# A change to a kernel

A Trainium2 kernel in Tile. Each change is traced through the code before it is run; then its result is given, and at the end why.

## The inputs

From the reference program:

~~~python
D_MODEL = 1024
BATCH = 1
SEQ = 512
DEPTH = 2
GRID_W = 64
CTX_LEN = 256
N_MIXERS = 3
N_HEADS = 16
N_KV_HEADS = 4
HEAD_DIM = 64
Q_PER_KV = N_HEADS // N_KV_HEADS
WINDOW = 128
ATTN_BLOCK = 128
ATTN_SCALE = HEAD_DIM ** -0.5
ROPE_BASE = 10000.0
ROPE_FREQS = HEAD_DIM // 4
CHUNK = 128
GMLP_WIDTH = D_MODEL
GMLP_GROUPS = 8
GMLP_GROUP_DIM = GMLP_WIDTH // GMLP_GROUPS
CONV_WIDTH = 3
N_EXPERTS = 16
N_EXPERT_GROUPS = 4
EXPERTS_PER_GROUP = N_EXPERTS // N_EXPERT_GROUPS
TOP_K = 2
D_EXPERT = 512
MOE_BLOCK = 128
ALPHA = (2 * DEPTH) ** 0.25
BETA = (8 * DEPTH) ** -0.25
LN_EPS = 1e-5
kernel_name = "hybrid_dit_interleaved_moe"
_drawn_inputs = setup_inputs
def setup_inputs(seed: int = 0) -> dict:
    key = jax.random.key(seed)
    keys = jax.random.split(key, 32)
    kgen = (keys[i] for i in range(32))
    D = D_MODEL
    def nrm(shape, scale):
        return jax.random.normal(next(kgen), shape, jnp.float32) * scale
    n_a = len(range(0, DEPTH, N_MIXERS))
    n_b = len(range(1, DEPTH, N_MIXERS))
    n_c = len(range(2, DEPTH, N_MIXERS))
    qkv_width = (N_HEADS + 2 * N_KV_HEADS) * HEAD_DIM
    return {
        "x": nrm((BATCH, SEQ, D), 1.0),
        "c": nrm((BATCH, D), 1.0),
        "ctx": nrm((BATCH, CTX_LEN, D), 1.0),
        "c_ctx": nrm((D,), 1.0),
        "w_mod": nrm((DEPTH, D, 6 * D), 0.5 * D ** -0.5),
        "b_mod": nrm((DEPTH, 6 * D), 0.02),
        "ln1_g": 1.0 + nrm((DEPTH, D), 0.02),
        "ln1_b": nrm((DEPTH, D), 0.02),
        "ln2_g": 1.0 + nrm((DEPTH, D), 0.02),
        "ln2_b": nrm((DEPTH, D), 0.02),
        "router_w": nrm((D, N_EXPERTS), D ** -0.5),
        "router_bias": nrm((N_EXPERTS,), 0.01),
        "moe_w1": nrm((DEPTH, N_EXPERTS, D, D_EXPERT), D ** -0.5),
        "moe_w3": nrm((DEPTH, N_EXPERTS, D, D_EXPERT), D ** -0.5),
        "moe_w2": nrm((DEPTH, N_EXPERTS, D_EXPERT, D), BETA * D_EXPERT ** -0.5),
        "a_w_qkv": nrm((n_a, D, qkv_width), D ** -0.5),
        "a_w_o": nrm((n_a, N_HEADS * HEAD_DIM, D), BETA * (N_HEADS * HEAD_DIM) ** -0.5),
        "a_sink": nrm((n_a, N_HEADS), 0.5),
        "b_w_in": nrm((n_b, D, 2 * GMLP_WIDTH), D ** -0.5),
        "b_b_in": nrm((n_b, 2 * GMLP_WIDTH), 0.02),
        "b_ln_g": 1.0 + nrm((n_b, GMLP_WIDTH), 0.02),
        "b_ln_b": nrm((n_b, GMLP_WIDTH), 0.02),
        "b_w_s": nrm((n_b, GMLP_GROUPS, CHUNK, CHUNK), 0.5 * CHUNK ** -0.5),
        "b_b_s": 1.0 + nrm((n_b, CHUNK, GMLP_GROUPS), 0.02),
        "b_w_out": nrm((n_b, GMLP_WIDTH, D), BETA * GMLP_WIDTH ** -0.5),
        "c_w_in": nrm((n_c, D, 3 * D), D ** -0.5),
        "c_w_conv": nrm((n_c, CONV_WIDTH, D), CONV_WIDTH ** -0.5),
        "c_w_out": nrm((n_c, D, D), BETA * D ** -0.5),
    }
def setup_inputs(seed=0):
    import zlib
    import numpy as np
    out = dict(_drawn_inputs(seed))
    spreads = {}
    factors = {'ctx': 5.907,
     'b_mod': 3.123,
     'a_sink': 64.0,
     'b_b_in': 8.0,
     'b_ln_g': 64.0,
     'b_ln_b': 64.0,
     'b_b_s': 38.935,
     'router_bias': 2.708}
    for name, (base, spread) in spreads.items():
        noise = np.random.default_rng([zlib.crc32(name.encode()), seed]).standard_normal(out[name].shape)
        drawn = base * np.exp(spread * noise) if base else spread * noise
        out[name] = jnp.asarray(drawn.astype(out[name].dtype))
    for name, factor in factors.items():
        out[name] = (out[name] * factor).astype(out[name].dtype)
    return out
~~~

## The kernel

This version passes the check below. Parts that the changes do not touch are left out, as marked.

~~~python
import math
from contextlib import ExitStack, contextmanager
import concourse.bass as bass
import concourse.tile as tile
from concourse import mybir
from concourse._compat import with_exitstack
F32 = mybir.dt.float32
F32R = mybir.dt.float32r
BF = mybir.dt.bfloat16
I32 = mybir.dt.int32
AF = mybir.ActivationFunctionType
OP = mybir.AluOpType
AX = mybir.AxisListType
ALPHA = 4.0 ** 0.25
EPS = 1e-5
D = 1024
T = 512
NT = 4
E = 16
NEG = -1.0e30
OOB = 16384.0
NS, NP, NU = 28, 12, 8
LOOK = 25
VIS = ([(-1, 64), (-1, 64), (4, 96), (0, 128), (8, 64), (5, 96), (6, 96), (9, 64), (7, 96), (1, 128), (10, 64), (11, 64),
# ... lines 25 to 27 left out
NOV = 10
NR = E - 2
def units_of(l):
    r, row = [], NOV * 128
    for v, (_, cap) in enumerate(VIS[l]):
        o = 0
        while o < cap:
            left = min(cap - o, 128 - row % 128)
            n = max(m for m in (128, 64, 32) if m <= left)
            r.append((v, o, n, row))
            o, row = o + n, row + n
    assert row % 128 == 0 and [u[2] for u in r[-2:]] == [64, 64]
    return r, row
UNITS = [units_of(l)[0] for l in range(2)]
ZR = [units_of(l)[1] - 128 for l in range(2)]
C_ID, C_COS, C_SIN, C_T16, C_PAIR, C_MISC, C_CAP, C_KEEP = 0, 128, 384, 640, 896, 912, 944, 1072
C_MP, C_MN, C_IOTA, C_TRI, C_SEL, C_SELX, C_END = 1072, 1200, 1328, 1456, 1584, 1712, 1840
def make_consts():
# ... lines 46 to 57 left out
    sgn = np.tile(np.concatenate([-np.ones(16), np.ones(16)]), 2)[None, :]
# ... lines 59 to 71 left out
    for l in range(2):
# ... lines 73 to 76 left out
        for v, (r, n) in enumerate(VIS[l]):
            k = NR + v if r < 0 else r
            cap[k], base[k] = n, first[v]
        a[:, C_CAP + 64 * l:C_CAP + 64 * l + E] = cap
# ... lines 81 to 83 left out
def hybrid_kernel(ctx: ExitStack, tc: tile.TileContext, A, out):
    nc = tc.nc
    V, SC, PE, GP, SP = nc.vector, nc.scalar, nc.tensor, nc.gpsimd, nc.sync
    cst = ctx.enter_context(tc.tile_pool(name="cst", bufs=1))
    S = ctx.enter_context(tc.tile_pool(name="s", bufs=NS))
    XP = ctx.enter_context(tc.tile_pool(name="xp", bufs=6))
    sm = ctx.enter_context(tc.tile_pool(name="sm", bufs=1))
    ps = ctx.enter_context(tc.tile_pool(name="ps", bufs=2, space=bass.MemoryType.PSUM))
    dr = ctx.enter_context(tc.tile_pool(name="dr", bufs=1, space=bass.MemoryType.DRAM))
    pass
    uid = [0]
    def nid():
        uid[0] += 1
        return uid[0]
    def slot(shape, dt=F32, nm="s"):
        return S.tile(shape, dt, name=f"{nm}{nid()}", tag="s")
    def xslot(shape, dt=F32, nm="x"):
        return XP.tile(shape, dt, name=f"{nm}{nid()}", tag="x")
    def pslot():
        return PP[0].tile([128, 640], F32, name=f"P{nid()}", tag="P")
    def hslot(shape, dt=F32, nm="h"):
        return PP[0].tile(shape, dt, name=f"{nm}{nid()}", tag="h")
    def uslot(shape, dt=F32, nm="u"):
        return PP[0].tile(shape, dt, name=f"{nm}{nid()}", tag="u")
    def psA():
        return ps.tile([128, 1024], F32, name=f"pa{nid()}", tag="A", bufs=2)
    def psB():
        return ps.tile([128, 512], F32, name=f"pb{nid()}", tag="B", bufs=2)
    def psT(dt=F32):
        return ps.tile([128, 512], dt, name=f"pt{nid()}", tag="T", bufs=2)
    def small(shape, dt=F32, nm="m", bufs=2):
        return sm.tile(shape, dt, name=f"{nm}_{nid()}", tag=nm, bufs=bufs)
    def tt2(shape, dt=F32, nm="t"):
        return sm.tile(shape, dt, name=f"{nm}_{nid()}", tag="t2", bufs=9)
    pieces = [("mod", 0, j) for j in range(16)]
    pieces += [("cT", 0), ("cT", 1)] + [("qkv", j) for j in range(4)]
    pieces += [("xT", j) for j in range(4)]
    pieces += [("qkv", j) for j in range(4, 12)]
    pieces += [("mt", 0, j) for j in range(16, 48)]
    for j in range(48):
        pieces += [("mt", 1, j)]
        if 20 <= j < 20 + 2 * NOV and j % 2:
            pieces += [("zero", (j - 20) // 2)]
    pieces += [("wo", j) for j in range(8)]
    def moe_pieces(l):
        r, us = [], UNITS[l]
        def use(v, js):
            r.extend(p for p in [("moe", l, v, j) for j in js] if p not in r)
        for i, (v, o, n, row) in enumerate(us):
            use(v, range(8))
            if i:
                use(us[i - 1][0], range(8, 12))
            if i == 1:
                use(v, range(8, 12))
        use(us[-1][0], range(8, 12))
        return r
    pieces += moe_pieces(0)
    pieces += [("winv", j) for j in range(8)] + [("winu", j) for j in range(8)]
    pieces += [("ws",)] + [("wout", j) for j in range(8)]
    pieces += moe_pieces(1)
    pos = {p: i for i, p in enumerate(pieces)}
    KSPLIT = ("qkv", "wo", "winv", "winu", "wout")
    raws, pairs, wdma = {}, {}, [None]
    issued, nsplit = [0], [0]
    LS, LR = [4], [8]
    limit = [pos["moe", 0, 2, 0]]
    regs = {}
    def issue(n):
        while issued[0] < min(n, limit[0]):
            p = pieces[issued[0]]
            if p[0] == "moe" and p[2] > 1:
                raws[p] = slot([128, 1024], F32, "ring")
                fetch(p[1], VIS[p[1]][p[2]][0], p[3], raws[p])
                issued[0] += 1
                continue
            if p[0] == "zero":
                with tc.issue_after(wdma[0].ins):
                    SP.dma_start(ydr[p[1] * 128:(p[1] + 1) * 128, :].rearrange("p (a b) -> p a b", b=128),
                                 zero[:, None, :].to_broadcast([128, D // 128, 128]))
                issued[0] += 1
                continue
            src = A[p[0]]
            for q in (p[1], NR + p[2], p[3]) if p[0] == "moe" else p[1:]:
                src = src[q]
            t = slot([128, 1024], F32, "raw")
            wdma[0] = SP.dma_start(t, src)
            raws[p] = t
            issued[0] += 1
    why = "an expert's number, and a count of blocks that the number of tokens bounds"
    def fetch(l, r, j, t):
        if (l, r) not in regs:
            regs[l, r] = nc.values_load(RT[l]["int"][0:1, r:r + 1], engines=[mybir.EngineType.SP], min_val=0,
                                        max_val=E - 1, skip_runtime_bounds_check_because=why)
        SP.dma_start(t, A["moe"][l, bass.ds(regs[l, r], 1), j].rearrange("a p n -> (a p) n"))
    def split(src):
        hi = slot([128, 1024], F32R, "wh")
        lo = slot([128, 1024], F32R, "wl")
        SC.copy(hi, src)
        V.tensor_sub(lo, src, hi.bitcast(F32))
        return hi, lo
    def ensure_split(n):
        while nsplit[0] < min(n, limit[0]):
            p = pieces[nsplit[0]]
            if p[0] not in KSPLIT:
                if p[0] == "zero":
                    issue(nsplit[0] + 1)
                elif nsplit[0] not in used:
                    return
            else:
                issue(nsplit[0] + 1)
                pairs[p] = split(raws[p])
            nsplit[0] += 1
    used = set()
    def raw(*p):
        i = pos[p]
        used.add(i)
        issue(i + 1)
        return raws[p]
    def hl(*p):
        ensure_split(pos[p] + 1)
        return pairs[p]
    def adv(*p):
        i = pos[p]
        issue(i + 1 + LR[0])
        ensure_split(i + 1 + LS[0])
        issue(i + 1 + LS[0] + LR[0])
    zero = cst.tile([128, 128], F32, name="zero")
    GP.memset(zero, 0.0)
    cols = cst.tile([128, 328], F32, name="cols")
    SP.dma_start(cols, A["cols"])
# ... lines 214 to 221 left out
    cc = cst.tile([128, C_KEEP], F32, name="cc")
    SP.dma_start(cc, A["consts"][:, :C_KEEP])
    issue(10)
    sinkv = cst.tile([128, 16], F32, name="sinkv")
    SP.dma_start(sinkv, A["sink"].to_broadcast([128, 16]))
    rb = cst.tile([128, 16], F32, name="rb")
    SP.dma_start(rb, A["rbias"].to_broadcast([128, 16]))
    onesf = cst.tile([128, 128], F32, name="onesf")
    GP.memset(onesf, 1.0)
    idf = cc[:, C_ID:C_ID + 128]
    cs = cst.tile([128, 8, 32], F32, name="cs")
    SC.activation(cs[:, :, 0:16], cvec[:, 0:8, None].to_broadcast([128, 8, 16]), AF.Silu)
    SC.activation(cs[:, :, 16:32], cvec[:, 8:16, None].to_broadcast([128, 8, 16]), AF.Silu)
    sel2 = cst.tile([128, 2], F32R, name="sel2")
    V.tensor_copy(sel2[:, 0:1], ct[:, C_SEL - C_KEEP:C_SEL - C_KEEP + 1])
    V.tensor_copy(sel2[:, 1:2], ct[:, C_SELX - C_KEEP:C_SELX - C_KEEP + 1])
    idr = cst.tile([128, 128], F32R, name="idr")
    V.tensor_copy(idr, idf)
    idb = cst.tile([128, 128], BF, name="idb")
    V.tensor_copy(idb, idf)
    mk = cst.tile([128, 2, 128], BF, name="mk")
    V.tensor_copy(mk.rearrange("p a b -> p (a b)"), ct[:, C_MP - C_KEEP:C_MP - C_KEEP + 256])
    iotab = cst.tile([128, 128], BF, name="iotab")
    V.tensor_copy(iotab, ct[:, C_IOTA - C_KEEP:C_IOTA - C_KEEP + 128])
    trib = cst.tile([128, 128], BF, name="trib")
    V.tensor_copy(trib, ct[:, C_TRI - C_KEEP:C_TRI - C_KEEP + 128])
    onesb = cst.tile([128, 128], BF, name="onesb")
    V.memset(onesb, 1.0)
    selr = cst.tile([128, 128], F32R, name="selr")
    V.tensor_copy(selr, ct[:, C_SEL - C_KEEP:C_SEL - C_KEEP + 128])
    nsink = cst.tile([128, 16], F32, name="nsink")
    V.tensor_scalar(nsink, sinkv, -1.0, None, op0=OP.mult)
    aux = cst.tile([128, 4, 4], BF, name="aux")
    GP.memset(aux, 0.0)
    V.tensor_copy(aux[:, :, 0], cc[:, C_MISC:C_MISC + 1].to_broadcast([128, 4]))
    V.tensor_copy(aux[:, :, 1], cc[:, C_MISC + 1:C_MISC + 5])
    GP.memset(aux[:, :, 2], 1.0)
    mdr = dr.tile([8, D], F32, name="mdr")
    hdr = dr.tile([T, D], F32, name="hdr")
    ydr = dr.tile([max(ZR) + 1, D], F32, name="ydr")
    for z in ZR:
        SP.dma_start(ydr[z:z + 1, :].rearrange("o (a b) -> (o a) b", b=128), zero[0:8, :])
    mcol = cst.tile([128, 16, 2], F32, name="mcol")
    mv = [cst.tile([128, 48], F32, name=f"mv{l}") for l in range(2)]
    gacc = {}
    def gemv(j):
        w = raw("mod", 0, j)
        if j % 4 == 0:
            gacc[0] = psB()
        p = gacc[0]
        c0 = (j // 2 % 2) * 256
        for k in range(4):
            PE.matmul(p[32 * k:32 * k + 32, c0:c0 + 256], cs[:, (j % 2) * 4 + k, :], w[:, k * 256:(k + 1) * 256],
                      start=(j % 2 == 0), stop=(j % 2 == 1), skip_group_check=True)
        adv("mod", 0, j)
        if j % 4 < 3:
            return
        n = j // 4
        ph = tt2([128, 512], F32R, "gph")
        pl = tt2([128, 512], F32R, "gpl")
        SC.copy(ph, p)
        V.tensor_sub(pl, p, ph.bitcast(F32))
        q = psT()
        for c in range(4):
            PE.matmul(q[:, 2 * c:2 * c + 2], ph[:, c * 128:(c + 1) * 128], sel2, start=(c == 0), stop=False,
                      skip_group_check=True)
            PE.matmul(q[:, 2 * c:2 * c + 2], pl[:, c * 128:(c + 1) * 128], sel2, start=False, stop=True,
                      skip_group_check=True)
        m = mcol[:, n * 4:n * 4 + 4, :]
        V.tensor_tensor(m, q[:, 0:8].rearrange("p (c t) -> p c t", t=2),
                        bcol[:, 0, n * 4:n * 4 + 4, None].to_broadcast([128, 4, 2]), op=OP.add)
        if n >= 2:
            V.tensor_scalar(m, m, 1.0, None, op0=OP.add)
    def gemt(l, j):
        w = raw("mt", l, j)
        if (j % 4 != 3 if l else j % 2):
            V.scalar_tensor_tensor(w, w, 1.0, srow[0], op0=OP.mult, op1=OP.mult, accum_out=mv[l][:, j:j + 1])
        else:
            GP.tensor_mul(w, w, srow[0])
            SC.activation(w, w, AF.Identity, accum_out=mv[l][:, j:j + 1])
        adv("mt", l, j)
        if j % 8 < 7:
            return
        i = j // 8
        m = mv[l][:, i * 8:i * 8 + 8]
        V.tensor_add(m, m, bcol[:, l, i * 8:i * 8 + 8])
        if i in (1, 4):
            V.tensor_scalar(m, m, 1.0, None, op0=OP.add)
        if i >= 2:
            q = psT()
            PE.transpose(q[0:8, 0:128], m, idf)
            r = tt2([8, 128], F32, "gr")
            SC.copy(r, q[0:8, 0:128])
            SC.dma_start(mdr[l * 4 + i - 2].rearrange("(a b) -> a b", b=128), r)
    def load_row(ap, nm="row", alloc=slot, q=SC):
        t = alloc([128, D], F32, nm)
        q.dma_start(t, ap.to_broadcast([128, D]))
        return t
    LS[0], LR[0] = 4, 14
    srow = []
    for j in range(16):
        gemv(j)
        if j == 11:
            srow.append(load_row(A["crow"], q=SP))
            SC.activation(srow[0], srow[0], AF.Silu)
    def hsplit(src, hi, lo, k, col, n):
        g, b = mcol[:, 8 + k, col:col + 1], mcol[:, k, col:col + 1]
        tmp = tt2([128, 512], F32, "ht")[:, :n]
        V.tensor_scalar(tmp, src, g, b, op0=OP.mult, op1=OP.add)
        SC.activation(hi, src, AF.Identity, bias=b, scale=g)
        V.tensor_sub(lo, tmp, hi.bitcast(F32))
    cT, hT = {}, {}
    att = ExitStack()
    PP = [att.enter_context(tc.tile_pool(name="ph", bufs=8))]
    for a in range(2):
        cr = raw("cT", a)
        hi, lo = slot([128, 4, 256], F32R, "cTh"), slot([128, 4, 256], F32R, "cTl")
        for k in range(4):
            hsplit(cr[:, k * 256:(k + 1) * 256], hi[:, k, :], lo[:, k, :], a * 4 + k, 1, 256)
            cT[a * 4 + k] = (hi[:, k, :], lo[:, k, :])
        adv("cT", a)
    for j in range(4):
        hl("qkv", j)
    for a in range(4):
        xr = raw("xT", a)
        hi, lo = hslot([128, 2, 512], F32R, "hTh"), hslot([128, 2, 512], F32R, "hTl")
        for k in range(2):
            hsplit(xr[:, k * 512:(k + 1) * 512], hi[:, k, :], lo[:, k, :], a * 2 + k, 0, 512)
            hT[a * 2 + k] = (hi[:, k, :], lo[:, k, :])
        issue(pos["xT", a] + 1 + LR[0])
    def proj(p, h, i, w, c):
        r = slice(i * 128, (i + 1) * 128)
        for j in range(4):
            wh, wl = hl(w, 4 * c + j)
            for kk in range(2):
                k = 2 * j + kk
                hh, hlo = h[k]
                o = slice(kk * 512, kk * 512 + 512)
                PE.matmul(p, hh[:, r], wh[:, o], start=(k == 0), stop=False)
                PE.matmul(p, hh[:, r], wl[:, o], start=False, stop=False)
                PE.matmul(p, hlo[:, r], wh[:, o], start=False, stop=(k == 7))
    def rope(p, t, nh):
# ... lines 364 to 383 left out
    def flush():
        while todo:
            todo.pop(0)()
    def kv_unit(i):
        p = psB()
        proj(p, hT if i < 4 else cT, i % 4, "qkv", 0)
        flush()
        if i < 4:
            kr = rope(p[:, :256], i, 4)
        else:
            kr = tt2([128, 512], F32, "rp1")[:, :256]
            V.tensor_copy(kr, p[:, 0:256])
        SC.copy(Vt[i // 3][:, i % 3, :], p[:, 256:512])
        kv_ = kr.rearrange("p (g d) -> p g d", d=64)[:, :, None, :].to_broadcast([128, 4, 2, 64])
        kh = tt2([128, 4, 2, 64], F32R, "kh")
        kl = tt2([128, 4, 2, 64], F32R, "kl")
        SC.copy(kh, kv_)
        V.tensor_tensor(kl, kv_, kh.bitcast(F32), op=OP.subtract)
        def tail():
            for s, src in ((0, kh), (1, kl)):
                pt = psT(F32R)
                for g in range(4):
                    PE.transpose(pt[:, g * 128:(g + 1) * 128], src[:, g].rearrange("p a d -> p (a d)"), idr)
                pv = pt.bitcast(F32).rearrange("p (g n) -> p g n", g=4)
                cp = SC.copy if s == 0 else V.tensor_copy
                if i < 4:
                    for b in range(2):
                        cp(kT[s][b][:, :, i * 128:(i + 1) * 128], pv[:, 2 * b:2 * b + 2])
                else:
                    cp(kTc[s][:, :, (i - 4) * 128:(i - 3) * 128], pv)
        todo.append(tail)
    LS[0], LR[0] = 4, 5
    for i in (4, 5, 0, 1, 2, 3):
        kv_unit(i)
    nmod = [16]
    def gem(n):
        for _ in range(n):
            if nmod[0] < 96:
                gemt(nmod[0] // 48, nmod[0] % 48)
                nmod[0] += 1
    def q_unit(c, t):
        p = psB()
        proj(p, hT, t, "qkv", 1 + c)
        flush()
        qr = rope(p, t, 8).rearrange("p (h d) -> p h d", d=64)
        qbs = []
        for s in range(2):
            qb = tt2([128, 4, 2, 64], F32R, "qb")
            SC.copy(qb[:, :, 0, :], qr[:, s * 4:s * 4 + 4])
            V.tensor_tensor(qb[:, :, 1, :], qr[:, s * 4:s * 4 + 4], qb[:, :, 0, :].bitcast(F32), op=OP.subtract)
            qbs.append(qb)
        qT[c, t] = slot([128, 8, 128], F32R, "qT")
        def tail():
            for s in range(2):
                pt = psT(F32R)
                for h in range(4):
                    PE.transpose(pt[:, h * 128:(h + 1) * 128], qbs[s][:, h].rearrange("p a d -> p (a d)"), idr)
                (SC.copy if s == 0 else V.tensor_copy)(qT[c, t][:, s * 4:s * 4 + 4, :],
                                                       pt.bitcast(F32).rearrange("p (g n) -> p g n", g=4))
        todo.append(tail)
    for c in range(2):
        adv("qkv", 4 * (c + 1) - 1)
        for t in range(4):
            q_unit(c, t)
            gem(4)
    flush()
    OT = {}
    LR[0] = 6
    def att_unit(t, p, prev):
        lo, hi = max(t - 1, 0), min(t + 2, 4)
        n = (hi - lo) * 128
        base = 512 - n
        tot = n + 256
        P = {}
        nm = small([128, 8], F32, "nm")
        sums = small([128, 8], F32, "sums")
        pv = att_pv(*prev) if prev else iter(())
        for j in range(8):
            g = p * 2 + j // 4
            q = qT[p, t][:, j, :]
            s2 = psA()
            PE.matmul(s2[:, base:512], q, kT[0][g // 2][:, g % 2, lo * 128:hi * 128], start=True, stop=False)
            PE.matmul(s2[:, base:512], q, kT[1][g // 2][:, g % 2, lo * 128:hi * 128], start=False, stop=False)
            PE.matmul(s2[:, 512:768], q, kTc[0][:, g, :], start=True, stop=False)
            PE.matmul(s2[:, 512:768], q, kTc[1][:, g, :], start=False, stop=True)
            if t > 0:
                PE.matmul(s2[:, base:base + 128], idb, mk[:, 0, :], start=False, stop=(t == 3))
            if t < 3:
                PE.matmul(s2[:, 384:512], idb, mk[:, 1, :], start=False, stop=True)
            reg = s2[:, base:768]
            P[j] = pslot()[:, :tot]
            V.tensor_scalar(P[j], reg, -0.125, nsink[:, p * 8 + j:p * 8 + j + 1], op0=OP.mult, op1=OP.min,
                            accum_out=nm[:, j:j + 1])
            SC.activation(P[j], P[j], AF.Exp, bias=nm[:, j:j + 1], scale=-1.0, accum_out=sums[:, j:j + 1])
            next(pv, None)
        es = small([128, 8], F32, "es")
        V.tensor_add(es, sinkv[:, p * 8:p * 8 + 8], nm)
        SC.activation(es, es, AF.Exp)
        V.tensor_add(es, sums, es)
        V.reciprocal(es, es)
        for _ in pv:
            pass
        return P, list(range(lo, hi)) + [4, 5], es
    def after(i, b, c=mybir.DependencyClass.NoSync):
        tc.add_manual_dep(i.ins, b.ins.name, mybir.DependencyInfo(
            c, mybir.DependencyReason.DATA), reason="order")
    def together(m, ready):
        after(m, ready, mybir.DependencyClass.Sync)
    def att_pv(t, p, P, kbs, es):
        po = psB()
        dg = [tt2([128, 4, 128], F32, "dg") for _ in range(2)]
        for a in range(2):
            gd = GP.tensor_tensor(dg[a], idf[:, None, :].to_broadcast([128, 4, 128]),
                                  es[:, a * 4:a * 4 + 4, None].to_broadcast([128, 4, 128]), op=OP.mult)
        nb = len(kbs)
        late = []
        for i, kb in enumerate(kbs):
# ... lines 501 to 508 left out
            def mm(i=i, kb=kb, tl=tl, cp=cp):
                m = []
                with tc.high_priority():
                    for a in range(2):
                        g = 2 * p + a
                        m.append(PE.matmul(po[a * 64:(a + 1) * 64, :], Vt[kb // 3][:, kb % 3, g * 64:(g + 1) * 64],
                                           tl[:, a, :], start=(i == 0), stop=(i == nb - 1), skip_group_check=True))
                together(m[0], cp)
# ... lines 517 to 533 left out
    PP[0] = att.enter_context(tc.tile_pool(name="pp", bufs=NP))
    prev = None
    for t in range(4):
        for p in range(2):
            cur = att_unit(t, p, prev)
            prev = (t, p) + cur
            gem(6)
    for _ in att_pv(*prev):
        pass
    gem(96)
    att.close()
    PP[0] = ctx.enter_context(tc.tile_pool(name="pu", bufs=NU))
    def ln_stats(z, w):
        st = small([128, 2, 6], F32, w + "st")
        for i in range(2):
            V.bn_stats(st[:, i, :], z[:, i * 512:(i + 1) * 512])
        return ln_rstd(st, w)
    def ln_rstd(st, w):
        mv = small([128, 2], F32, w + "mv")
        V.bn_aggr(mv, st)
        v = small([128, 3], F32, w + "nv")
        V.tensor_scalar(v[:, 0:1], mv[:, 1:2], EPS, None, op0=OP.add)
        y = newton([v[:, i:i + 1] for i in range(3)], w)
        nmr = small([128, 1], F32, w + "nm")
        V.scalar_tensor_tensor(nmr, mv[:, 0:1], -1.0, y, op0=OP.mult, op1=OP.mult)
        return y, nmr
    @contextmanager
    def in_order(*engines):
        traced = nc.cur_bb.bb.instructions
        n = len(traced)
        yield
        before = {}
        for i in traced[n:]:
            for e in engines:
                if i.engine == e.engine:
                    if e in before:
                        tc.add_manual_dep(i, before[e].name, mybir.DependencyInfo(
                            mybir.DependencyClass.NoSync, mybir.DependencyReason.DATA), reason="order")
                    before[e] = i
    def last_norm(l, X, py, gf):
        R = RT[l]
# ... lines 575 to 581 left out
        def rows(t, u, y):
            for n in range(2):
                PE.matmul(o[t][n], R["oT"][n * 64:n * 64 + 64, u, t * 128:(t + 1) * 128], y[n * 64:n * 64 + 64, :],
                          start=(u == 0), stop=(u == 1))
        for t in range(4):
            rows(t, 0, R["yp"])
        def add(t, n):
            ns = slice(n * 512, n * 512 + 512)
            V.scalar_tensor_tensor(X[t][:, ns], o[t][n], 1.0, X[t][:, ns], op0=OP.mult, op1=OP.add,
                                   accum_out=s[:, t, n:n + 1])
        def mean(t):
            V.tensor_scalar(nmu[:, t:t + 1], s[:, t, 0:1], s[:, t, 1:2], -1.0 / D, op0=OP.add, op1=OP.mult)
            for n in range(2):
                j = tt2([128, 512], F32, "sq")
                SC.activation(j, X[t][:, n * 512:n * 512 + 512], AF.Square, bias=nmu[:, t:t + 1],
                              accum_out=q[:, t, n:n + 1])
        def var(t):
            w = v[t // 2][:, 0, t % 2:t % 2 + 1]
            V.tensor_scalar(w, q[:, t, 0:1], q[:, t, 1:2], 1.0 / D, op0=OP.add, op1=OP.mult)
            V.tensor_scalar(w, w, EPS, None, op0=OP.add)
        def norm(i):
            var(2 * i)
            var(2 * i + 1)
            y = newton([v[i][:, k] for k in range(3)], "x", 2)
            nmr = small([128, 2], F32, "xm")
            V.tensor_mul(nmr, nmu[:, 2 * i:2 * i + 2], y)
            return y, nmr
# ... lines 609 to 618 left out
    def newton(v, w, n=1):
# ... lines 620 to 626 left out
        for i in range(3):
            if n == 1:
                V.scalar_tensor_tensor(u, y, v[i], y, op0=OP.mult, op1=OP.mult)
            else:
                V.tensor_mul(u, y, y)
                V.tensor_mul(u, u, v[i])
# ... lines 633 to 635 left out
    RT = {}
    NG = [ZR[l] // 128 + 1 - NOV for l in range(2)]
    def ln1_rows(l):
        ga = load_row(mdr[l * 4:l * 4 + 1, :], alloc=uslot)
        g1 = load_row(A["ln1_g"][l:l + 1, :], alloc=uslot)
        b1 = load_row(A["ln1_b"][l:l + 1, :], alloc=uslot)
        SC.mul(g1, g1, ALPHA)
        SC.mul(b1, b1, ALPHA)
# ... lines 644 to 656 left out
        R = {}
# ... lines 658 to 661 left out
        V.tensor_copy(R["be"], q[:, 0:16])
# ... lines 663 to 682 left out
        def logits():
            pt = psT()
            for k in range(4):
                PE.transpose(pt[:, k * 128:(k + 1) * 128], x[:, n * 512 + k * 128:n * 512 + (k + 1) * 128], idf)
            zt = tt2([128, 512], F32, "zt")
            SC.copy(zt, pt)
            for k in range(4):
                PE.matmul(lg[:, t * 16:(t + 1) * 16], zt[:, k * 128:(k + 1) * 128], RT[l]["rwg"][:, n * 4 + k, :],
                          start=(t + n + k == 0), stop=(n + k == 4), skip_group_check=True)
        return logits
    def route(l, s):
        R = RT[l]
# ... lines 695 to 698 left out
        def order(v, n, r, a, b):
            vj = v[:, :, None, :].to_broadcast([128, n, 4, 4])
            vi = v[:, :, :, None].to_broadcast([128, n, 4, 4])
            V.tensor_tensor(a, vj, vi, op=OP.is_equal)
            V.tensor_tensor(a, a, pair[:, None, :, :].to_broadcast([128, n, 4, 4]), op=OP.mult)
            V.tensor_tensor(b, vj, vi, op=OP.is_gt)
            V.tensor_add(a, a, b)
            V.tensor_reduce(r, a, axis=AX.X, op=OP.add)
# ... lines 707 to 727 left out
    def plan(l):
        R = RT[l]
# ... lines 730 to 765 left out
        def places():
            kr = R["kr"] = small([128, 4, 16], F32, "pkr", 1)
            V.tensor_copy(kr[:, :, NR:], R["key"][:, :, NR:])
            for i in range(2):
                ts = slice(2 * i, 2 * i + 2)
                q = tt2([128, 2, NR, NR], F32, "pq")
                V.tensor_tensor(q, R["key"][:, ts, None, :NR].to_broadcast([128, 2, NR, NR]),
                                pm[:, None].to_broadcast([128, 2, NR, NR]), op=OP.mult)
                V.tensor_reduce(kr[:, ts, :NR], q, axis=AX.X, op=OP.add)
        def rows():
            def al(x):
                return x[:, None, :].to_broadcast([128, 4, 16])
# ... lines 778 to 789 left out
            Q = small([128, 4, 16], F32, "pQ", 1)
# ... lines 791 to 824 left out
    def tokens(gi, hot, n):
        p = psB()
        for i in range(n):
            for t in range(4):
                oh = small([128, 128], BF, "oh", 6)
                hot(oh, i, t)
                PE.matmul(p[:, i * 4:i * 4 + 4], oh, aux[:, t, :], start=(i == 0 and t == 0), stop=(t == 3),
                          skip_group_check=True)
        r = small([128, NOV, 4], F32, "sr")[:, :n]
        V.tensor_copy(r.rearrange("p a b -> p (a b)"), p[:, :n * 4])
        ix = small([128, NOV], F32, "six")[:, :n]
        iv = small([128, NOV], F32, "siv")[:, :n]
        V.scalar_tensor_tensor(ix, r[:, :, 1], 128.0, r[:, :, 0], op0=OP.mult, op1=OP.add)
        V.tensor_scalar(iv, r[:, :, 2], -OOB, OOB, op0=OP.mult, op1=OP.add)
        return V.tensor_add(gi, ix, iv)
    def slots(l, g0, g1):
        R = RT[l]
        def hot(oh, i, t):
            r0 = (NOV + g0 + i) * 128
            for v, (r, cap) in enumerate(VIS[l]):
                a = next(row for w, o, n, row in UNITS[l] if w == v)
                c0, c1 = max(a, r0), min(a + cap, r0 + 128)
                if c0 < c1:
                    k = R["key"][:, t, NR + v:NR + v + 1] if r < 0 else R["kr"][:, t, r:r + 1]
                    V.tensor_scalar(oh[:, c0 - r0:c1 - r0], iotab[:, :c1 - c0], k, -float(c0 - a), op0=OP.subtract,
                                    op1=OP.is_equal)
        return tokens(R["gi"][:, g0:g1], hot, g1 - g0)
    last = [None]
    def gather(gi, xg=None):
        if xg is None:
            xg = uslot([128, D], F32, "xg")
        GP.memset(xg, 0.0)
        last[0] = GP.indirect_dma_start(out=xg, out_offset=None, in_=hdr,
                                        in_offset=bass.IndirectOffsetOnAxis(ap=gi, axis=0),
                                        bounds_check=T - 1, oob_is_err=False)
        return xg
    def to_xT(l, xg, xt=None):
        xt = xt or uslot([128, 8, 128], F32, "xt")
        for a in range(2):
            pt = psT()
# ... lines 865 to 867 left out
            for k in range(4):
# ... lines 869 to 871 left out
                if a:
                    SC.activation(o, i, AF.Identity, bias=b, scale=g)
                else:
                    V.tensor_scalar(o, i, g, b, op0=OP.mult, op1=OP.add)
        return xt
    def parts(n, p):
        if n == 128:
            return [p[:, h * 512:h * 512 + 512] for h in range(2)]
        return [p[h * n:h * n + n, :n * 8] for h in range(128 // n)]
    def gemm1(n, xt, c, get, adv):
        p = psA() if n == 128 else psB()
        to = parts(n, p)
        for k in range(8):
            w = get(k).rearrange("p (m h c) -> p h m c", m=2, h=len(to))
            for h, o in enumerate(to):
                PE.matmul(o.rearrange("p (m c) -> p m c", m=2), xt[:, k, c:c + n], w[:, h], start=(k == 0), stop=(k == 7),
                          skip_group_check=True)
            adv()
        return p if n == 128 else p[:, :n * 8]
    def glu(n, p, s=None):
        m = 2 if n == 128 else 1
        c = 128 if n == 32 else 256
        s = s or tt2([128, m, c], F32, "si")
        pv = p.rearrange("p (h c) -> p h c", h=m)
        SC.activation(s, pv[:, :, :c], AF.Silu)
        V.tensor_mul(s, s, pv[:, :, c:])
        return s
    def to_hT(n, s, hh=None):
        pt = psT()
        m = n // 32
        sv = s.rearrange("p h c -> p (h c)")
        for k in range(m):
            PE.transpose(pt[:, k * 128:(k + 1) * 128], sv[:, k * 128:(k + 1) * 128], idf)
        hh = hh or tt2([128, m * 128], F32, "hh")
        SC.copy(hh, pt[:, :m * 128])
        if n == 64:
            return [hh[:, f % 2 * 128 + f // 2 * 64:f % 2 * 128 + f // 2 * 64 + 64] for f in range(4)]
        return [hh[:, f * n:(f + 1) * n] for f in range(4)]
    def gemm2(n, ht, get, adv):
        py = psA() if n == 128 else psB()
        to = parts(n, py)
        for f in range(4):
            w = get(8 + f).rearrange("p (h c) -> p h c", h=len(to))
            for h, o in enumerate(to):
                PE.matmul(o, ht[f], w[:, h], start=(f == 0), stop=(f == 3), skip_group_check=True)
            adv()
        return py if n == 128 else py[:, :n * 8]
    def store(n, row, py, gf, ys=None):
        ys = ys or uslot([128, n * 8], F32, "ys")
        V.tensor_mul(ys, py, gf[n])
        if n == 128:
            GP.dma_start(ydr[row:row + 128, :], ys)
        else:
            for h in range(128 // n):
                GP.dma_start(ydr[row:row + n, h * n * 8:(h + 1) * n * 8], ys[h * n:h * n + n, :])
    def last_slots(l):
        R = RT[l]
# ... lines 929 to 937 left out
                                op0=OP.is_equal)
                oh = oh.rearrange("p a b -> p (a b)")
                PE.transpose(pt[:, t * 128:(t + 1) * 128], oh, idf)
                PE.matmul(q[:, u:u + 1], oh, R["gl"][:, u, t:t + 1], start=(u + t == 0), stop=(t == 3),
                          skip_group_check=True)
            SC.copy(R["oT"][:, u, :], pt)
        V.tensor_copy(R["gs"], q[:, 0:2])
    def collect(l, a, alloc):
        R = RT[l]
        for t in range(4):
            R["y", t, a] = alloc([128, D], F32, "y")
            GP.indirect_dma_start(out=R["y", t, a], out_offset=None, in_=ydr[:ZR[l] + 1, :],
                                  in_offset=bass.IndirectOffsetOnAxis(ap=R["row"][:, a, t:t + 1], axis=0),
                                  bounds_check=ZR[l], oob_is_err=False)
    def combine(l, a, X):
        R = RT[l]
        for t in range(4):
            V.scalar_tensor_tensor(X[t], R["y", t, a], R["g"][:, a, t:t + 1], X[t], op0=OP.mult, op1=OP.add)
    def moe(l, rest, X):
        R = RT[l]
        gfr = mdr[l * 4 + 3:l * 4 + 4, :]
        gf = {128: load_row(gfr, alloc=xslot)}
        gs = xslot([128, 768], F32, "gfs")
        gf[64], gf[32] = gs[:, :512], gs[:, 512:]
        for n in (64, 32):
            for h in range(128 // n):
                SC.dma_start(gf[n][h * n:h * n + n, :], gfr[:, h * n * 8:(h + 1) * n * 8].to_broadcast([n, n * 8]))
        xg = {}
        slots(l, 0, 1)
        xg[0] = gather(R["gi"][:, 0:1])
        places, rows, gates = plan(l)
        places()
        listed = slots(l, 1, 4)
        for g in (1, 2):
            xg[g] = gather(R["gi"][:, g:g + 1])
        first = pos["moe", l, 0, 0]
        limit[0] = len(pieces) if l else pos["winu", 0]
        done = [0]
        units = UNITS[l]
        n = len(units)
        xt = {0: to_xT(l, xg[0])}
        pend = None
        def stage(i):
            v = units[i][0]
            lastuse = i + 1 == n or units[i + 1][0] != v
            def adv():
                if lastuse:
                    done[0] += 1
                    issue(first + done[0] + LOOK)
            return lambda j: raw("moe", l, v, j), adv
        def fin():
            i, ht = pend
            py = gemm2(units[i][2], ht, *stage(i))
            if i < n - 2:
                store(units[i][2], units[i][3], py, gf)
            elif i == n - 2:
                R["yp"] = slot([128, 512], F32, "ys")
                V.scalar_tensor_tensor(R["yp"], py, R["gs"][:, 0:1], gf[64], op0=OP.mult, op1=OP.mult)
            return py
        for i, (v, o, m, row) in enumerate(units):
            g, c = row // 128 - NOV, row % 128
            p = gemm1(m, xt[g], c, *stage(i))
            s = glu(m, p)
            if i == 0:
                with tc.issue_after(rows().ins):
                    rest(0, 4)
            if c == 0 and 2 < g + 2 < NG[l]:
                xg[g + 2] = gather(R["gi"][:, g + 2:g + 3])
            if c + m == 128 and g + 1 < NG[l]:
                if g:
                    xt[g + 1] = to_xT(l, xg[g + 1])
                else:
                    with tc.issue_after(listed.ins):
                        xt[g + 1] = to_xT(l, xg[g + 1])
                if g and g + 3 < NG[l]:
                    slots(l, g + 3, g + 4)
            if i == n // 2:
# ... lines 1015 to 1019 left out
            if i == n - 2:
                collect(l, 1, uslot)
                collect(l, 0, slot)
            if i == n - 1:
                combine(l, 1, X)
            pend = (i, to_hT(m, s))
            if c + m == 128 and g == 1:
                more(l, gf)
        py = fin()
        combine(l, 0, X)
        limit[0] = len(pieces) if l else pos["moe", 1, 2, 0]
        return py, gf[64]
    def more(l, gf):
        R = RT[l]
        nb, cb = R["nb"], R["cb"]
        n = nc.values_load(R["int"][0:1, NR:], min_val=0, max_val=NOV, skip_runtime_bounds_check_because=why)
        ys = uslot([128, D], F32, "ys")
        xg = uslot([128, D], F32, "xg")
        xt = uslot([128, 8, 128], F32, "xt")
        pre = [slot([128, 1024], F32, "over") for _ in range(3)]
        e16 = cc[:, C_MISC + 8:C_MISC + 8 + NOV]
        cum, sh = small([128, 16], F32, "oc", 1), [128, NOV, 16]
        one, eo = small(sh, F32, "oo", 1), small([128, NOV], F32, "oe", 1)
        ko, off = small([128, 4, NOV], F32, "ok", 1), small([128, 16], F32, "of", 1)
        oi, oj = small([128, NOV], I32, "oi", 1), small([128, NOV], I32, "oj", 1)
        def lists():
            buf = tt2([128, 256], F32, "pq").rearrange("p (a b) -> p a b", b=16)
# ... lines 1047 to 1049 left out
            V.tensor_reduce(cum, q, axis=AX.X, op=OP.add)
            q = buf[:, :NOV, :]
            V.tensor_tensor(q, cum[:, None, :].to_broadcast(sh), e16[:, :, None].to_broadcast(sh), op=OP.is_le)
            V.tensor_reduce(eo, q, axis=AX.X, op=OP.add)
# ... lines 1054 to 1058 left out
            V.scalar_tensor_tensor(off, off, -128.0, cb[:, 0, :], op0=OP.mult, op1=OP.add)
            q = buf[:, :NOV, :]
            V.tensor_tensor(q, one, off[:, None, :].to_broadcast(sh), op=OP.mult)
            V.tensor_reduce(eo, q, axis=AX.X, op=OP.add)
            V.scalar_tensor_tensor(eo, e16, 128.0, eo, op0=OP.mult, op1=OP.add)
            for t in range(4):
                q = buf[:, :NOV, :]
                V.tensor_tensor(q, one, R["key"][:, t, None, :].to_broadcast(sh), op=OP.mult)
                V.tensor_reduce(ko[:, t, :], q, axis=AX.X, op=OP.add)
            V.tensor_tensor(ko, ko, eo[:, None, :].to_broadcast([128, 4, NOV]), op=OP.subtract)
            def hot(oh, i, t):
                V.tensor_scalar(oh, iotab, ko[:, t, i:i + 1], None, op0=OP.is_equal)
            tokens(oj, hot, NOV)
        def block(i):
            gather(oj[:, i:i + 1], xg)
            e = nc.values_load(oi[0:1, i:i + 1], engines=[mybir.EngineType.SP], min_val=0, max_val=E - 1,
                               skip_runtime_bounds_check_because=why)
            src = A["moe"][l, bass.ds(e, 1)].rearrange("a j p n -> (a j) p n")
            def get(j):
                SP.dma_start(pre[j % 3], src[j])
                return pre[j % 3]
            to_xT(l, xg, xt)
            s = glu(128, gemm1(128, xt, 0, get, lambda: None), si)
            py = gemm2(128, to_hT(128, s, hh), get, lambda: None)
            store(128, i * 128, py, gf, ys)
        si, hh = tt2([128, 2, 256], F32, "si"), tt2([128, 512], F32, "hh")
        with tc.If(n > 0):
            lists()
            block(0)
            for i in range(1, NOV):
                with tc.If(n > i):
                    block(i)
    def mix_out(l, name, X, lh):
# ... lines 1092 to 1098 left out
        for n in range(2):
            for t in range(4):
# ... lines 1101 to 1103 left out
                if n:
                    x = X[t]
                    rstd, nmr = ln_rstd(st[:, t], "a")
                    def sig(t=t, rstd=rstd, nmr=nmr):
                        R = RT[l]
                        u = small([128, 16], F32, "ru")
                        V.scalar_tensor_tensor(u, R["se"], nmr, R["be"], op0=OP.mult, op1=OP.add)
                        V.scalar_tensor_tensor(u, lg[:, t * 16:(t + 1) * 16], rstd, u, op0=OP.mult, op1=OP.add)
                        return SC.activation(s[:, t, :], u, AF.Sigmoid)
# ... lines 1113 to 1115 left out
            adv(name, 4 * n + 3)
        issue(pos["moe", l, 2, 0])
        RT[l]["s"] = s
        route(l, s)
        def rest(t0, t1):
            for t in range(t0, t1):
                V.tensor_mul(X[t], X[t], g1)
                V.tensor_add(X[t], X[t], b1)
# ... lines 1124 to 1128 left out
    py, gf = moe(0, rest, X0)
    binv = load_row(A["binv"], alloc=uslot)
    X = X0
    lg2 = load_row(A["ln2_g"][0:1, :], alloc=uslot)
    lb2 = load_row(A["ln2_b"][0:1, :], alloc=uslot)
    for j in range(4):
        hl("winv", j)
    gc = small([128, 8], F32, "gc2", 1)
    bc = small([128, 8], F32, "bc2", 1)
# ... lines 1138 to 1143 left out
    def pre(t):
        x = X[t]
        ts = slice(t * 128, (t + 1) * 128)
        for a in range(2):
# ... lines 1148 to 1152 left out
            for k in range(4):
                kk = a * 4 + k
                o, i = tmp[:, k * 128:(k + 1) * 128], pt[:, k * 128:(k + 1) * 128]
                if k > 3:
                    SC.activation(o, i, AF.Identity, bias=bc[:, kk:kk + 1], scale=gc[:, kk:kk + 1])
                else:
                    V.tensor_scalar(o, i, gc[:, kk:kk + 1], bc[:, kk:kk + 1], op0=OP.mult, op1=OP.add)
            for b in range(2):
# ... lines 1161 to 1167 left out
    def vhalf(t, n):
        ns = slice(n * 512, n * 512 + 512)
        p = psB()
        proj(p, gk, t, "winv", n)
        v = vv[t][:, ns]
        V.tensor_add(v, p, binv[:, ns])
        SC.activation(v, v, AF.Gelu_apprx_tanh)
    def vnorm(t):
        v = vv[t]
        rstd, nmr = ln_stats(v, "c")
        SC.activation(v, v, AF.Identity, bias=nmr, scale=rstd)
    for t, (y, nmr) in zip((0, 2), last_norm(0, X, py, gf)):
        for i in range(2):
            SC.activation(X[t + i], X[t + i], AF.Identity, bias=nmr[:, i:i + 1], scale=y[:, i:i + 1])
    with in_order(V, SC):
        pre(0)
        pre(1)
        vhalf(0, 0)
        pre(2)
        vhalf(1, 0)
        pre(3)
        vhalf(2, 0)
        for j in range(4, 8):
            hl("winv", j)
        vhalf(3, 0)
    LS[0], LR[0] = 0, 4
    adv("winv", 7)
    for t in range(4):
        vhalf(t, 1)
        vnorm(t)
    bsr = load_row(A["bs"], alloc=uslot)
    wsr = raw("ws")
    p = psA()
    for n in range(2):
        PE.matmul(p[:, n * 512:n * 512 + 512], onesf, wsr[:, n * 512:n * 512 + 512], start=True, stop=True)
    bs = uslot([128, D], F32, "bs")
    for f in range(8):
        fs = slice(f * 128, f * 128 + 128)
        V.scalar_tensor_tensor(bs[:, fs], p[:, fs], gcol[:, 8 + f:9 + f], bsr[:, fs], op0=OP.mult, op1=OP.add)
    LS[0], LR[0] = 2, 4
    gated = []
    for f in range(8):
        wh, wl = hl("winu", f)
        p = psB()
        for k in range(8):
            ws = slice(k * 128, k * 128 + 128)
            PE.matmul(p, wh[:, ws], gk[k][0], start=(k == 0), stop=False)
            PE.matmul(p, wh[:, ws], gk[k][1], start=False, stop=False)
            PE.matmul(p, wl[:, ws], gk[k][0], start=False, stop=(k == 7))
        adv("winu", f)
        uT = tt2([128, 512], F32, "uT")
        SC.activation(uT, p, AF.Gelu_apprx_tanh, bias=binu[:, f:f + 1])
        p = psT()
        for t in range(4):
            PE.matmul(p[:, t * 128:(t + 1) * 128], vv[t][:, f * 128:(f + 1) * 128],
                      wsr[:, f * 128:(f + 1) * 128], start=(t == 0), stop=(t == 3), skip_group_check=True)
        tm = tt2([128, 512], F32, "sg")
        V.scalar_tensor_tensor(tm.rearrange("p (t n) -> p t n", t=4), p.rearrange("p (t n) -> p t n", t=4),
                               gcol[:, f:f + 1], bs[:, None, f * 128:(f + 1) * 128].to_broadcast([128, 4, 128]),
                               op0=OP.mult, op1=OP.add)
        V.tensor_mul(tm, tm, uT)
        gp = slot([128, 2, 512], F32R, "gp")
        SC.copy(gp[:, 0, :], tm)
        V.tensor_sub(gp[:, 1, :], tm, gp[:, 0, :].bitcast(F32))
        gated.append(gp)
    rest = mix_out(1, "wout", X, lambda t, c, s: gated[c][:, s, t * 128:(t + 1) * 128])
    py, gf = moe(1, rest, X)
    g2 = load_row(A["ln2_g"][1:2, :])
    b2 = load_row(A["ln2_b"][1:2, :])
    for t, (y, nmr) in zip((0, 2), last_norm(1, X, py, gf)):
        for i in range(2):
            x = X[t + i]
            SC.activation(x, x, AF.Identity, bias=nmr[:, i:i + 1], scale=y[:, i:i + 1])
            V.tensor_mul(x, x, g2)
            (GP if t == 0 else V).tensor_add(x, x, b2)
            SP.dma_start(out[0, (t + i) * 128:(t + i + 1) * 128, :], x)
def host_arrays(inputs):
    import numpy as np
    g = {k: np.asarray(v) for k, v in inputs.items() if not k.startswith("c_w_")}
    r = {}
    c = np.ascontiguousarray
    r["x"] = c(g["x"][0].reshape(4, 128, D))
    r["xT"] = c(g["x"][0].T.reshape(4, 2, 128, T).transpose(0, 2, 1, 3).reshape(4, 128, 1024))
    r["cT"] = c(g["ctx"][0].T.reshape(2, 4, 128, 256).transpose(0, 2, 1, 3).reshape(2, 128, 1024))
    w = g["w_mod"].reshape(2, 2, 4, 128, 24, 256).transpose(0, 4, 1, 3, 2, 5)
    r["mod"] = c(w.reshape(2, 48, 128, 1024)[:1, :16])
    r["mt"] = c(g["w_mod"].transpose(0, 2, 1).reshape(2, 48, 128, 1024))
    r["crow"] = c(g["c"])
    ln = np.stack([g["ln1_g"], g["ln1_b"], g["ln2_g"], g["ln2_b"]], 1)
# ... lines 1257 to 1274 left out
    w = g["b_w_in"][0].reshape(8, 128, 2048)
    r["winu"] = c(w[:, :, :1024].reshape(8, 128, 8, 128).transpose(2, 1, 0, 3).reshape(8, 128, 1024))
    r["winv"] = c(w[:, :, 1024:].reshape(4, 2, 128, 2, 512).transpose(3, 0, 2, 1, 4).reshape(8, 128, 1024))
    r["binv"] = c(g["b_b_in"][:, 1024:])
    r["ws"] = c(g["b_w_s"][0].transpose(2, 0, 1).reshape(128, 1024))
    r["bs"] = c(g["b_b_s"][0].T.reshape(1, 1024))
    r["wout"] = c(g["b_w_out"][0].reshape(4, 2, 128, 2, 512).transpose(3, 0, 2, 1, 4).reshape(8, 128, 1024))
    r["consts"] = make_consts()
    return r
def kernel(**inputs):
    import concourse.bacc as _bacc
    from concourse.bass_utils import run_bass_kernel_spmd as _run
    nc = _bacc.Bacc("TRN2", target_bir_lowering=False, num_devices=1)
    arrays = host_arrays(inputs)
    A = {k: nc.dram_tensor("in_" + k, a.shape, mybir.dt.from_np(a.dtype), kind="ExternalInput").ap()
         for k, a in arrays.items()}
    out = nc.dram_tensor("out_x", (1, T, D), F32, kind="ExternalOutput").ap()
    with tile.TileContext(nc, schedule_with_timeline_sim=True) as tc:
        hybrid_kernel(tc, A, out)
    r = _run(nc, [{"in_" + k: a for k, a in arrays.items()}], core_ids=[0])
    return r.results[0]["out_x"]
~~~

## The check

Each version is built for the chip and then run in the instruction-level simulator with its race detector on. The run must end, and the outputs must be finite and agree with the reference within bounds. A version can fail by a data race, a semaphore race, a deadlock, NaN or inf, wrong values, a read of memory that it has not written, or a refusal by the build. The simulator fills memory that was never written with NaN and refuses most reads of bytes that still belong to an earlier tile. Tile gives a tile its slot at its first write; tiles of one tag take their slots in the order in which the code first writes them, while other ready work may be reordered; a deadlock over slots is found when the kernel is built.

## Change 1, to the kernel above

~~~diff
--- before.py
+++ after.py
@@ -120,10 +120,10 @@
     pieces += [("xT", j) for j in range(4)]
     pieces += [("qkv", j) for j in range(4, 12)]
     pieces += [("mt", 0, j) for j in range(16, 48)]
-    for j in range(48):
+    for j in range(32):
         pieces += [("mt", 1, j)]
-        if 20 <= j < 20 + 2 * NOV and j % 2:
-            pieces += [("zero", (j - 20) // 2)]
+        if 8 <= j < 8 + 2 * NOV and j % 2:
+            pieces += [("zero", (j - 8) // 2)]
     pieces += [("wo", j) for j in range(8)]
     def moe_pieces(l):
         r, us = [], UNITS[l]
@@ -138,7 +138,9 @@
         use(us[-1][0], range(8, 12))
         return r
     pieces += moe_pieces(0)
-    pieces += [("winv", j) for j in range(8)] + [("winu", j) for j in range(8)]
+    pieces += [("winv", j) for j in range(8)]
+    for j in range(8):
+        pieces += [("winu", j), ("mt", 1, 32 + 2 * j), ("mt", 1, 33 + 2 * j)]
     pieces += [("ws",)] + [("wout", j) for j in range(8)]
     pieces += moe_pieces(1)
     pos = {p: i for i, p in enumerate(pieces)}
@@ -257,6 +259,7 @@
     V.tensor_copy(aux[:, :, 1], cc[:, C_MISC + 1:C_MISC + 5])
     GP.memset(aux[:, :, 2], 1.0)
     mdr = dr.tile([8, D], F32, name="mdr")
+    sdr = dr.tile([1, D], F32, name="sdr")
     hdr = dr.tile([T, D], F32, name="hdr")
     ydr = dr.tile([max(ZR) + 1, D], F32, name="ydr")
     for z in ZR:
@@ -294,7 +297,7 @@
             V.tensor_scalar(m, m, 1.0, None, op0=OP.add)
     def gemt(l, j):
         w = raw("mt", l, j)
-        if (j % 4 != 3 if l else j % 2):
+        if (j % 4 != 3 if l and j < 32 else j % 2):
             V.scalar_tensor_tensor(w, w, 1.0, srow[0], op0=OP.mult, op1=OP.mult, accum_out=mv[l][:, j:j + 1])
         else:
             GP.tensor_mul(w, w, srow[0])
@@ -324,6 +327,7 @@
         if j == 11:
             srow.append(load_row(A["crow"], q=SP))
             SC.activation(srow[0], srow[0], AF.Silu)
+            SC.dma_start(sdr, srow[0][0:1, :])
     def hsplit(src, hi, lo, k, col, n):
         g, b = mcol[:, 8 + k, col:col + 1], mcol[:, k, col:col + 1]
         tmp = tt2([128, 512], F32, "ht")[:, :n]
@@ -418,7 +422,7 @@
     nmod = [16]
     def gem(n):
         for _ in range(n):
-            if nmod[0] < 96:
+            if nmod[0] < 80:
                 gemt(nmod[0] // 48, nmod[0] % 48)
                 nmod[0] += 1
     def q_unit(c, t):
@@ -445,7 +449,7 @@
         adv("qkv", 4 * (c + 1) - 1)
         for t in range(4):
             q_unit(c, t)
-            gem(4)
+            gem(2)
     flush()
     OT = {}
     LR[0] = 6
@@ -1205,6 +1209,7 @@
         fs = slice(f * 128, f * 128 + 128)
         V.scalar_tensor_tensor(bs[:, fs], p[:, fs], gcol[:, 8 + f:9 + f], bsr[:, fs], op0=OP.mult, op1=OP.add)
     LS[0], LR[0] = 2, 4
+    srow[0] = load_row(sdr, alloc=uslot)
     gated = []
     for f in range(8):
         wh, wl = hl("winu", f)
@@ -1215,6 +1220,8 @@
             PE.matmul(p, wh[:, ws], gk[k][1], start=False, stop=False)
             PE.matmul(p, wl[:, ws], gk[k][0], start=False, stop=(k == 7))
         adv("winu", f)
+        for j in range(2):
+            gemt(1, 32 + 2 * f + j)
         uT = tt2([128, 512], F32, "uT")
         SC.activation(uT, p, AF.Gelu_apprx_tanh, bias=binu[:, f:f + 1])
         p = psT()
~~~

### Trace

1. The diff in order.
- `pieces`: layer 1 `mt` goes from 48 to 32 entries ahead of `wo`, and the `zero` window moves from 20 to 8.
- `pieces`: after `winv`, each `("winu", j)` is followed by `("mt", 1, 32+2j)` and `("mt", 1, 33+2j)`. `("ws",)` still follows.
- `sdr`: new DRAM tile [1, 1024].
- `gemt`: the engine choice changes for layer 1, j >= 32.
- After `srow[0]` gets its Silu, its row 0 is stored to `sdr`.
- `gem`: the stop goes from 96 to 80, and the q loop uses `gem(2)`.
- Before the `winu` loop, `srow[0] = load_row(sdr, alloc=uslot)` adds one tile of tag "u".
- In the `winu` loop, two `gemt` calls follow `adv("winu", f)`. They use raws of tag "s", and a `psT` plus a `t2` tile when j % 8 == 7.

2. Zero pieces. Odd j from 9 to 27 gives (j-8)//2 = 0, 1, ..., 9. That is ten blocks, equal to `NOV`, and all j < 32. The first one comes after many `mt` pieces, so `wdma[0]` is set. This closes.

3. Counts of `gem`. `nmod` starts at 16. The q loop has 8 units at 2, which makes 32. The attention loop has 8 units at 6, which makes 80. `gem(96)` then does nothing. Pieces 80..95 are layer 1, j = 32..47, and the new loop covers 32+2f+j for f 0..7. Every column of `mv[1]` is written once. This closes.

4. `(j % 4 != 3 if l and j < 32 else j % 2)` parses as a conditional with condition `l and j < 32`. For j = 32 the else value is 0, so `GP.tensor_mul` and `SC.activation` run. For j = 33 the Vector form runs. All operands are in SBUF. `w` is a raw slot written in place, as before. Legal.

5. Who writes `sdr`? `SC.dma_start(sdr, srow[0][0:1, :])` comes after the Silu, and `load_row(sdr)` reads it much later through the same DRAM tile, so the dependency is tracked. `crow` was broadcast to all partitions, so row 0 holds everything. Values agree.

6. Readers of `mdr` rows for layer 1. i = 4 (j = 39) and i = 5 (j = 47) store rows 6 and 7 inside the loop. The printed reader of row 7 is `gfr` in `moe(1, ...)`, and `mix_out(1, ...)` also comes after the loop. The row 4 store (i = 2) is at j = 23, before the cut. No read precedes its write in the printed lines.

7. Does `ensure_split` still reach each `winu` piece? `hl("winu", 0)` goes to its own position. `hl("winu", 1)` must pass mt 32 and mt 33, and these must be in `used`, otherwise the function returns and `pairs[p]` is missing. `gemt(1, 32)` and `gemt(1, 33)` in trip f = 0 call `raw`, which does `used.add(i)`. After mt 33, `adv` runs `ensure_split(i + 3)`, splits winu 1, and returns at mt 34, unused. Trip 4 goes the same way with mt 40 and 41. Trip 7 ends at mt 47, and then `ws` is in `used`, so the scan goes on to `wout`. No missing key.

8. How many raws are issued before the loop? `adv("winv", 7)` with `LS[0], LR[0] = 0, 4` issues winu 0, mt 32, mt 33 and winu 1. No `winu` is split, because `ensure_split(i + 1)` ends at winv 7. Then, before the loop, comes `wsr = raw("ws")`. That calls `issue(pos["ws"] + 1)`, and `issue` walks every piece in order. The limit is `pos["moe", 1, 2, 0]`, beyond `ws`. Before the change this meant 8 winu + ws = 9 raws. Now it means 8 winu + 16 mt + ws = 25 tiles of tag "s", with `ws` last. `NS` is 28.

9. Can any of the 24 earlier raws be released before `ws` is written?
A `winu` raw is released by `split`, whose `hi = slot(...)` and `lo = slot(...)` are tag "s" tiles first written in code after `ws`. Tiles of one tag take slots in code order, so no winu split can run before `ws` has its slot.
An `mt` raw is released by `gemt`, which takes no "s" tile, and could be reordered ahead. It reads `srow[0]`, now a "u" tile. The order of tag "u" there is `bsr`, `bs`, `srow[0]`. `bs` is first written by `V.scalar_tensor_tensor(bs[:, fs], p[:, fs], ...)`, whose `p` comes from `PE.matmul(..., onesf, wsr[...])`. So the new `srow[0]` gets its slot only after `ws` has landed, and every `gemt` of 32..47 waits on that.
Neither kind is released before `ws`, so all 25 must be held together.

10. Is there room for 25? The other long-lived tiles at this point are `gk` and `vv`. `gk[k][0]` and `gk[k][1]` are 512 columns wide for 8 values of k: 8 x 4 KiB, or eight slots, taking them as F32R like the weights they multiply. `vv[t]` is 1024 wide: four slots. All are read inside the winu loop, so they cannot be freed earlier. The allocation lines of `gk` and `vv` are in `pre` and its neighbourhood, partly left out, so their pools are bounded by size instead.
- Tag "u" has 8 slots, and `bsr` and `bs` need two, leaving 6. Eight `gk` slots cannot sit there.
- Tag "x" has 6 slots and `X` holds 4, leaving 2.
- S, XP, the u pool and `t2` take 112 + 24 + 32 + 18 = 186 KiB. With about 208 KiB usable, by the Trainium skill's SBUF page, only 22 KiB remain for all constants and small tiles. `cc` alone is 4.2 KiB and `cols` 1.3 KiB. A separate 32 KiB home for `gk` does not fit.
With u and x filled to the last slot, 12 - 8 = 4 slots would still fall in S, and 4 + 25 = 29 > 28. With the natural layout, `gk` in S and `vv` in u, it is 8 + 25 = 33.

11. Could the winv pairs or older raws loosen this? They are finished by `vhalf` and release their slots without needing `ws`. They only add temporary load, and the count in step 10 already assumes them gone. So the cycle stands: the `ws` DMA waits for an "s" slot. That slot waits for a winu split (behind `ws` in the tag) or a `gemt` (behind `srow[0]`, behind `bs`, behind `ws`).

12. Remaining place: `gemt` at j = 39 and 47 takes a `psT` and a `t2` tile between `adv` and `uT`. Both are short-lived: the transpose is read by `SC.copy`, and `r` by a DMA. No hold there.

13. Weighing. The piece order, counts, values and reads of the new DRAM row hold. The one fault is that `raw("ws")` now pulls 16 `mt` raws into S ahead of `ws`, which none of their consumers can precede. It does not depend on timing and would be met while slots are assigned at build. The hidden allocation of `gk` is the only uncertainty, and the size bound leaves it little room. The forecast is a deadlock over the slots of tag "s".

Verdict before the run: it deadlocks (chance of passing: 5 in 100).

### Result

The version deadlocked.

~~~text
DeadlockException: Deadlock detected!
Tile raw1467_7108 (needed by I-7109, InstDMACopy from kernel.py::171) is waiting for a slot of tag 's' of pool 's' (bufs=28); all of that tag's slots are held by gh1356_6513, gh1358_6515, gh1360_6517, gh1362_6519, gl1357_6514, gl1359_6516, gl1361_6518, gl1363_6520, raw1422_6874, raw1423_6876, raw1424_6878, raw1425_6880, raw1455_7084, raw1456_7086, raw1457_7088, raw1458_7090, raw1459_7092, raw1460_7094, raw1461_7096, raw1462_7098, raw1463_7100, raw1464_7102, raw1465_7104, raw1466_7106, v1364_6521, v1365_6522, v1366_6523, v1367_6524.
If the tiles on a line above must be live at the same time, raise bufs= for their tag or give some of them another tag.
  line 1299, in kernel: with tile.TileContext(nc, schedule_with_timeline_sim=True) as tc:
~~~

## Trying a fix

Steps 8 to 11 found it: 8 `gh`/`gl`, 4 `v` and 16 `raw` tiles fill 28 slots of 's', and `raw1467` waits while `ws` is still unissued. The repair must put `ws` ahead of the interleaved pieces; ending the layer 0 limit at `ws` preserves the earlier load.

~~~diff
--- before.py
+++ after.py
@@ -139,8 +139,8 @@
         return r
     pieces += moe_pieces(0)
-    pieces += [("winv", j) for j in range(8)]
+    pieces += [("winv", j) for j in range(8)] + [("ws",)]
     for j in range(8):
         pieces += [("winu", j), ("mt", 1, 32 + 2 * j), ("mt", 1, 33 + 2 * j)]
-    pieces += [("ws",)] + [("wout", j) for j in range(8)]
+    pieces += [("wout", j) for j in range(8)]
     pieces += moe_pieces(1)
     pos = {p: i for i, p in enumerate(pieces)}
@@ -976,5 +976,5 @@
             xg[g] = gather(R["gi"][:, g:g + 1])
         first = pos["moe", l, 0, 0]
-        limit[0] = len(pieces) if l else pos["winu", 0]
+        limit[0] = len(pieces) if l else pos["ws",]
         done = [0]
         units = UNITS[l]
~~~

`raw("ws")` now pulls in nothing behind it. In trip 6 the count is 8 `gk`, 4 `vv`, `ws`, 7 `gp`, the `winu` 7 pair and 5 raws: 27 of 28. In trip 7 the `gk` and `vv` tiles can go before `gp` needs a slot. `ws` is used before `hl("winu", 0)` scans past it. The remaining risk is that narrow margin, or a left-out early reader of layer 1 modulation. Chance of passing: 84 in 100.

The patched version passed the check.

The run confirms that the patched version builds without the slot cycle and passes; it was not run on a chip. The patch cures the fault and keeps the whole of change 1. The try's "must" is too strong: moving ws ahead is one repair, and the message names others, such as another tag for some of the tiles, which were not tried. It gives up one place of prefetch: `adv("winv", 7)` now issues ws where it issued winu 1. The limit hunk was not run alone, so its need is unproven. The forecast's places for `gk` and `vv` rest on left-out allocation lines.

## Why change 1 failed

The deciding rule, from the check's slot rules, is that tiles of one tag take slots in code order of first write, so a tile on which the release of others depends must not stand behind them when they can fill all the slots of the tag. Before change 1, `raw("ws")` forced only 8 winu raws and ws: with the 12 long-lived tiles, 12 + 9 = 21 slots of `NS` = 28. Change 1 made this 12 + 25 = 37, and neither a winu split nor a `gemt` of 32..47 could run before ws had its slot. With ws first, `adv("winv", 7)` leaves ws, winu 0, mt 32 and mt 33: 12 + 4 = 16.

On a chip. The build stops while the instructions are being ordered, so no program exists and nothing reaches a chip.

The trace in hindsight. The forecast was right, by the real cause. Steps 8 and 9 decided it.

Step 10 is false in "`vv` in u, it is 8 + 25 = 33": the message lists four `v` tiles in pool "s", likely `vv`, so the demand is 12 + 25 = 37. Its "`X` holds 4" in tag "x" rested on left-out allocation lines. Its lower bound of 29 already exceeded 28.

The message all but settles the doubt about where `gk` lives: `gh` and `gl`, likely its two halves, hold eight "s" slots. The patched version passed with ws moved ahead, as those steps imply.

To carry over. When pieces are inserted into an in-order prefetch list, count the tiles that a later out-of-turn `raw(...)` forces to be issued. Add the long-lived holders of that tag. If the sum exceeds the tag's slots, check that enough of the consumers which would free them do not depend, even through another tag's order, on the piece fetched.
